# A change to a kernel

A Trainium2 kernel in raw Bass. Each change is traced through the code before it is run; then its result is given, and at the end why.

## The inputs

From the reference program:

~~~python
D_MODEL = 1024
BATCH = 1
SEQ = 256
DEPTH = 1
DEC_BATCH = 8
DEC_SEQ = 4
PAST_LEN = 2048
PAGE_SIZE = 128
D_MIX = D_MODEL
D_CONV = D_MIX // 2
D_POOL = D_MIX - D_CONV
CONV_HEADS = 8
CONV_W = 3
POOL_WINDOWS = (2, 4, 8, 16)
N_POOL_GROUPS = len(POOL_WINDOWS)
POOL_GROUP = D_POOL // N_POOL_GROUPS
POOL_BUF = max(POOL_WINDOWS) - 1
D_IN = 3 * D_CONV + D_POOL
N_EXPERTS = 32
TOP_K = 4
D_FF = D_MODEL
SWIGLU_LIMIT = 7.0
SWIGLU_ALPHA = 1.702
EPS = 1e-5
kernel_name = "hymba_conv_pool_moe_step"
_drawn_inputs = setup_inputs
def setup_inputs(seed: int = 0) -> dict:
    key = jax.random.key(seed)
    ks = jax.random.split(key, 20)
    f = jnp.float32
    n = lambda k, s, sc: jax.random.normal(k, s, f) * sc
    return {
        "x_prompt": n(ks[0], (BATCH, SEQ, D_MODEL), 1.0),
        "x_sample": n(ks[1], (DEC_BATCH, DEC_SEQ, D_MODEL), 1.0),
        "state_conv": n(ks[2], (DEPTH, DEC_BATCH, CONV_W - 1, D_CONV), 1.0),
        "state_pool": n(ks[3], (DEPTH, DEC_BATCH, POOL_BUF, D_POOL), 1.0),
        "norm_mix_g": 1.0 + n(ks[4], (DEPTH, D_MODEL), 0.01),
        "w_in": n(ks[5], (DEPTH, D_MODEL, D_IN), D_MODEL ** -0.5),
        "conv_w": n(ks[6], (DEPTH, CONV_W, D_CONV), CONV_W ** -0.5),
        "pool_w": n(ks[7], (DEPTH, N_POOL_GROUPS, POOL_GROUP, POOL_GROUP), POOL_GROUP ** -0.5),
        "pool_scale": 1.0 + n(ks[8], (DEPTH, D_POOL), 0.1),
        "w_out": n(ks[9], (DEPTH, D_MIX, D_MODEL), D_MIX ** -0.5),
        "norm_ffn_g": 1.0 + n(ks[10], (DEPTH, D_MODEL), 0.01),
        "router_w": n(ks[11], (DEPTH, D_MODEL, N_EXPERTS), D_MODEL ** -0.5),
        "router_b": n(ks[12], (DEPTH, N_EXPERTS), 0.01),
        "exp_w1": n(ks[13], (DEPTH, N_EXPERTS, D_MODEL, 2 * D_FF), D_MODEL ** -0.5),
        "exp_b1": n(ks[14], (DEPTH, N_EXPERTS, 2 * D_FF), 0.01),
        "exp_w2": n(ks[15], (DEPTH, N_EXPERTS, D_FF, D_MODEL), D_FF ** -0.5),
        "exp_b2": n(ks[16], (DEPTH, N_EXPERTS, D_MODEL), 0.01),
        "final_norm_g": 1.0 + n(ks[17], (D_MODEL,), 0.01),
    }
def setup_inputs(seed=0):
    import zlib
    import numpy as np
    out = dict(_drawn_inputs(seed))
    spreads = {}
    factors = {'router_b': 2.938, 'exp_b1': 8.0, 'exp_b2': 8.0, 'final_norm_g': 5.725}
    for name, (base, spread) in spreads.items():
        noise = np.random.default_rng([zlib.crc32(name.encode()), seed]).standard_normal(out[name].shape)
        drawn = base * np.exp(spread * noise) if base else spread * noise
        out[name] = __import__('jax').numpy.asarray(drawn.astype(out[name].dtype))
    for name, factor in factors.items():
        out[name] = (out[name] * factor).astype(out[name].dtype)
    return out
~~~

## The kernel

This version passes the check below. Parts that the changes do not touch are left out, as marked.

~~~python
from contextlib import ExitStack
import concourse.bass as bass
from concourse import mybir
F32 = mybir.dt.float32
F32R = mybir.dt.float32r
I32 = mybir.dt.int32
U32 = mybir.dt.uint32
ALU = mybir.AluOpType
ACT = mybir.ActivationFunctionType
AX = mybir.AxisListType
P = 128
BANK = 512
# ... lines 13 to 18 left out
SLOTS = 64
# ... lines 20 to 23 left out
        self.sem, self.base, self.n = sem, 0, 0
    def inc(self, instruction, by=1):
# ... lines 26 to 29 left out
def hybrid_moe_layer(nc, x_prompt, x_sample, state_conv, state_pool, norm_mix_g, w_in, conv_w,
# ... lines 31 to 33 left out
    _, NP, D = x_prompt.shape
    NB, NT, _ = x_sample.shape
    NS = NB * NT
# ... lines 37 to 39 left out
    E = router_w.shape[2]
    F = exp_w2.shape[2]
    KD = D // P
    KC = DC // P
    NTILE = (T + P - 1) // P
    rows = [min(P, T - P * t) for t in range(NTILE)]
# ... lines 46 to 55 left out
    CY = CL - CB
    ctx = ExitStack()
    with ctx:
        def sb(name, shape, dt=F32):
            return ctx.enter_context(nc.sbuf_tensor(name, shape, dt))
        def sem(name):
            return ctx.enter_context(nc.semaphore(name))
        ring = sb("ring", [P, UNITS, 2, CHUNK])
        ring_at = nc.sbuf_base - 4 * UNITS * 2 * CHUNK
# ... lines 65 to 70 stand in the diff
        bias_at = nc.sbuf_base - 4 * 3 * BANK
# ... lines 72 to 78 stand in the diff
        pick_table = sb("pick_table", [P, E + 2])
        pick_logits = sb("pick_logits", [P, E + 1])
        ident = sb("ident", [P, P])
        before = sb("before", [P, P])
        ones = sb("ones", [P, P])
        slot_id = sb("slot_id", [P, SLOTS])
        vecs = sb("vecs", [P, 5 * KD])
        router_g = sb("router_g", [P, KD, E])
        bias_e = sb("bias_e", [P, E])
# ... lines 88 to 92 left out
        rms = sb("rms", [P, 3, NTILE])
# ... lines 94 to 99 left out
        combine = sb("combine", [P, NTILE, E + 2])
        rank = sb("rank", [P, NTILE, E + 2])
# ... lines 102 to 105 left out
        psum = ctx.enter_context(nc.psum_tensor("psum", [P, 8, BANK], F32))
# ... lines 107 to 147 left out
        z_pool_parts = nc.alloc_sbuf_tensor_at("z_pool_parts", [P, NG, 2 * T], F32R, offset=ring_at + 4 * (back_half + KD * D + KC * CL))
        bias_parts = nc.alloc_sbuf_tensor_at("bias_parts", [P, 3, BANK], F32R, offset=bias_at)
        extra = flat_work[:, 6 * D:8 * D]
# ... lines 151 to 153 left out
        gain_rows = extra[0:KD // 2, 1536:1536 + 2 * P]
        cache_rows = extra[:, 1024:1024 + DC]
        bias_high = [nc.alloc_sbuf_tensor_at(f"bias_high{i}", [P, BANK], F32R, offset=work_at + 4 * own)
# ... lines 157 to 164 stand in the diff
        z_conv = flat_h[:, 0:KC * T].rearrange("p (k n) -> p k n", k=KC)
        z_conv_parts = nc.alloc_sbuf_tensor_at("z_conv_parts", [P, KC, 2 * T], F32R, offset=work_at + 4 * KC * T)
        HIGH, LOW = slice(0, T), slice(T, 2 * T)
        OUT_BLOCKS = [(k, n) for ks in (range(KC, KD), range(KC)) for n in range(YN) for k in ks]
        IN_BLOCKS = 4 * KD
        conv_rows = sum_a[0:NB * CB].rearrange("p k n -> p (k n)")[:, 0:DC]
        pool_rows = sum_b[0:NB * PB].rearrange("p k n -> p (k n)")[:, 0:DPL]
        last_at = 6 * D + 768
        last_v = last_at + KC * NB * CB
        last_s = last_v + NG * PB
        u_last = flat_work[:, last_at:last_v].rearrange("p (k n) -> p k n", k=KC)
        v_first = flat_work[:, last_v:last_s].rearrange("p (k n) -> p k n", k=NG)
        v_last = flat_work[:, last_s:last_s + NG * NS].rearrange("p (k n) -> p k n", k=NG)
# ... lines 178 to 184 stand in the diff
            return (m + KC) % KD
        FINAL_DVE = ((0, 0), (2, 1), (0, 1))
        FINAL_ACT = ((1, 0), (1, 1), (2, 0))
        LAST_BANKS = (6, 7, 2, 3, 4, 5)
# ... lines 189 to 195 stand in the diff
        FIRST_SQUARES, LAST_SQUARES = NTILE, 3 * NTILE
        G_MIX, CONV_W, SCALE, G_FFN = 0, KD, KD + 3 * KC, 2 * KD + 2 * KC
# ... lines 198 to 222 left out
        cache_stored = sem("cache_stored")
# ... lines 224 to 256 left out
        x_rest_copied = sem("x_rest_copied")
        cache_ready = sem("cache_ready")
        shifted_ready = sem("shifted_ready")
        exp_ready = sem("exp_ready")
        mask_ready = sem("mask_ready")
# ... lines 262 to 267 stand in the diff
        bias_high_ready = sem("bias_high_ready")
        bias_step = sem("bias_step")
        first_ready = sem("first_ready")
        first_read = sem("first_read")
# ... lines 272 to 274 left out
        gated_ready = sem("gated_ready")
        g_ready = sem("g_ready")
# ... lines 277 to 298 left out
        final_act = sem("final_act")
        final_dve = sem("final_dve")
        block = ctx.enter_context(nc.Block())
        def gather_order(h, b):
            return (0, 1) if isinstance(h, int) and h + b == 1 else (1, 0)
        def lows_on_pool(c):
            return c + 1 - sum(own <= c for own in LOW_ON_DVE)
        def tails(v, begin, end, pad):
            return v[:, :, begin:end].rearrange("p k (b t) -> p k b t", b=NB)[:, :, :, pad:pad + NT]
        def samples(v):
            return v[:, :, NP:T].rearrange("p k (b t) -> p k b t", b=NB)
        def natural(v, a):
            return v.rearrange("p (a q j) -> p a q j", a=a, j=2)
        def permuted(v, a):
            return v.rearrange("p (a j q) -> p a q j", a=a, j=2)
        def reg(engine, value, top):
            return value if isinstance(value, int) else engine.snap(value, min_val=0, max_val=top)
# ... lines 316 to 326 left out
        def _(sp):
            nc.sync.dma_start(x_acc[0:NS, 2, :], x_sample.rearrange("b t d -> (b t) d")).then_inc(x_landed[2], 16)
            nc.sync.dma_start(x_acc[:, 0, :], x_prompt[0][0:P, :]).then_inc(x_landed[0], 16)
            nc.sync.dma_start(x_acc[:, 1, :], x_prompt[0][P:2 * P, :]).then_inc(x_landed[1], 16)
            for j, col in enumerate(IN_COLUMNS):
                w_in_cols = w_in[0][:, col * DC:(col + 1) * DC].rearrange("(k p) n -> p k n", p=P)
                if j == 0:
# ... lines 334 to 337 left out
                    for src, at_row in ((conv_w[0].rearrange("w (k c) -> (w k) c", c=P), CONV_W),
                                        (pool_scale[0].rearrange("(k c) -> k c", c=P), SCALE),
                                        (norm_ffn_g[0].rearrange("(k c) -> k c", c=P), G_FFN)):
                        nc.sync.dma_start(vec_rows[at_row:at_row + src.shape[0], :], src).then_inc(vecs_landed, 16)
# ... lines 342 to 347 left out
            for part in range(2):
                for c in range(W1N):
                    row = 2 * E * (c % 2) + E * part
                    nc.sync.dma_start(bias_rows[row:row + E, c // 2, :],
                                      exp_b1[0][:, c * BANK:(c + 1) * BANK]).then_inc(bias_landed, 16)
                for c in range(YN):
                    row = 2 * E * c + E * part
                    nc.sync.dma_start(bias_rows[row:row + E, 2, :],
                                      exp_b2[0][:, c * BANK:(c + 1) * BANK]).then_inc(bias_landed, 16)
# ... lines 357 to 430 left out
            def store_half(t, n):
                own = slice(n * BANK, (n + 1) * BANK)
                nc.sync.dma_start(y_prompt[0][t * P:(t + 1) * P, own], x_norm[:, t, own]).then_inc(stored, 16)
# ... lines 434 to 441 left out
            nc.sync.dma_start(y_sample.rearrange("b t d -> (b t) d"), x_norm[0:NS, 2, :]).then_inc(stored, 16)
# ... lines 443 to 445 left out
        def _(pe):
            mm = nc.tensor.matmul
# ... lines 448 to 465 left out
            for j in range(4):
# ... lines 467 to 474 left out
                for k in range(KD):
                    if j == 0 and k == 0:
                        pe.wait_ge(x_low_ready, 1)
                    elif j == 0:
# ... lines 479 to 484 left out
                        if k == 7:
# ... lines 486 to 500 left out
                            nc.tensor.transpose(psum[:, 2, 0:4 * KD], vec_rows[:], ident[0:4 * KD, 0:4 * KD]).then_inc(front_t, 1)
# ... lines 502 to 517 left out
                    if KD * j + k in LOW_ON_DVE:
                        pe.wait_ge(dve_low_ready, LOW_ON_DVE.index(KD * j + k) + 1)
# ... lines 520 to 592 left out
            def add_b1(h, b, banks=range(W1N)):
                pe.wait_ge(picked_b1, 2 * h + b + 1)
                for c in banks:
                    own = slice(2 * E * (c % 2), 2 * E * (c % 2 + 1))
                    mm(psum[:, c, :], pick_b1[own], bias_parts[own, c // 2, :], start=True, stop=False,
                       skip_group_check=True)
            def add_b2(h, b, y_bank=4):
                pe.wait_ge(picked_b2, 2 * h + b)
                for c in range(YN):
# ... lines 602 to 627 stand in the diff
                    for k in range(4):
                        at_col = (4 * c + k) * P
                        last = nc.tensor.transpose(psum[:, 6 + c, k * P:(k + 1) * P],
                                                   gathered_rows[:, at_col:at_col + P], ident[:])
                    last.then_inc(gt_ready, 1)
            def turn_back(h, b):
                pe.wait_ge(gated_ready, 2 * h + b + 1)
# ... lines 635 to 645 left out
            def turn_caches():
# ... lines 647 to 649 left out
                for i in range(KC):
                    own = slice(i * P, (i + 1) * P)
# ... lines 652 to 656 left out
            def first_product(h, b, i, j, first=False, late=False):
# ... lines 658 to 660 left out
                    pe.wait_ge(landed[slot], 96 * h + 32 * (at_unit // UNITS + 1))
                for c in range(W1N):
                    if late and c == W1N - 1:
# ... lines 664 to 670 stand in the diff
                    last.then_inc(used, 1)
            def second_product(h, b, at_unit, i, h8=None, thirds=False, y_bank=4, between=None):
                slot = at_unit % UNITS
# ... lines 674 to 696 left out
            def spread_tile(h, b, j):
# ... lines 698 to 707 left out
                mm(psum[0:rows[t], 6 + j % 2, :], z, y_low[:, c, :], start=False, stop=True).then_inc(spread, 1)
            def period(h, b, first=False, spreads=True, final=False):
                direct = first and isinstance(h, int)
                second = isinstance(h, int) and h + b == 1
                if not direct:
# ... lines 713 to 715 left out
                else:
                    add_b1(h, b, (2,))
# ... lines 718 to 726 stand in the diff
                        elif not first:
                            pe.wait_ge(h_t_read, 4 * h + 2 * b)
                        turn_back(h, b)
                    for j in range(2):
# ... lines 731 to 739 stand in the diff
                    if second and i == 1:
                        turn_caches()
# ... lines 742 to 753 left out
            def last_tile(h8, j, bank, start):
# ... lines 755 to 757 left out
                mm(psum[0:rows[t], bank, :], z, y_low[:, c, :], start=False, stop=True).then_inc(spread, 1)
# ... lines 759 to 781 left out
            def round_of(r):
                h0 = reg(nc.tensor, r * HALF, ROUNDS * HALF)
                if isinstance(r, int):
                    pe.wait_ge(bias_step, 6)
                    pe.wait_ge(x_half_copied, 2)
                    pe.wait_ge(x_norm_ready, 2)
                    add_b1(0, 0, range(2))
                    keep_awake(3, ident[:], bank=7)
                    pe.wait_ge(x_norm_ready, NTILE)
# ... lines 791 to 816 left out
        def _(act):
            A = nc.scalar.activation
# ... lines 819 to 825 left out
            def high_parts(first, end):
                for c in range(first, end):
# ... lines 828 to 846 left out
                    A(w_high[:, c % 3, :], block, ACT.Copy).then_inc(w_high_ready, 1)
            def high_x(first, end):
                for k in range(first, end):
                    act.wait_ge(x_t_ready, k + 1)
                    A(x_parts[:, 0, k, :], psum[:, k % 4, 0:T], ACT.Copy,
                      scale=vecs[:, G_MIX + k:G_MIX + k + 1]).then_inc(x_high_ready, 1)
# ... lines 853 to 874 left out
            for g in range(NG):
                A(z_pool_parts[:, g, HIGH], psum[:, 4 + g, 0:T], ACT.Copy,
                  scale=vecs[:, SCALE + g:SCALE + g + 1]).then_inc(z_pool_high_ready, 1)
            high_parts(IN_BLOCKS, IN_BLOCKS + 2)
            for i in range(3 + NB):
# ... lines 880 to 882 left out
                if i < 9:
                    part, q = divmod(i, 3)
                    if q == 0:
                        A(bias_high[part][:], bias_rows[:, part, :], ACT.Copy).then_inc(bias_high_ready, 1)
                    else:
                        if q == 1:
                            act.wait_ge(bias_high_ready, part + 1)
                        own = slice(2 * E * (q - 1), 2 * E * (q - 1) + E)
# ... lines 891 to 894 left out
            for m in range(KD):
# ... lines 896 to 898 left out
                A(x1_sq[:, m, :], x1_t[:, m, :], ACT.Square).then_inc(x1_sq_ready, 1)
            act.wait_ge(logit_parts_ready, 1)
            A(logit_parts, psum[:, 7, 0:T], ACT.Copy).then_inc(logit_parts_read, 1)
            def copy_half(t):
                act.wait_ge(x1_turned, t + 1)
                A(x_acc[0:rows[t], t, 0:BANK], psum[0:rows[t], TURNED_BANKS[0][t], :], ACT.Copy).then_inc(x_half_copied, 1)
            def norm_x(n, t):
                A(permuted(x_norm[0:rows[t], t, n * BANK:(n + 1) * BANK], 2),
                  natural(psum[0:rows[t], TURNED_BANKS[n][t], :], 2), ACT.Copy,
                  scale=rms[0:rows[t], 1, t:t + 1]).then_inc(x_norm_ready, 1)
# ... lines 909 to 912 left out
            norm_x(0, 0)
            act.wait_ge(shifted_ready, 1)
            A(shifted[:], shifted[:], ACT.Exp).then_inc(exp_ready, 1)
# ... lines 916 to 932 stand in the diff
                    act.wait_ge(g_ready, 4 * h + 2 * b + i - 1)
                    A(gathered_rows[:, c * BANK:(c + 1) * BANK], psum[:, 6 + c, :], ACT.Copy).then_inc(g_read, 1)
            def copy_gathered_t(h, b):
# ... lines 936 to 942 stand in the diff
                    act.wait_ge(h_t_ready, 4 * h + 2 * b + c - 1)
                    A(h_t[:, 4 * c:4 * c + 4], psum[:, 6 + c, :], ACT.Copy).then_inc(h_t_read, 1)
            def copy_caches():
                act.wait_ge(cache_ready, 1)
                for at_row, n in ((0, CB), (32, NB * CB), (64, PB), (96, NS)):
                    last = A(cache_rows[at_row:at_row + n], psum[at_row:at_row + n, CACHE_BANK, :], ACT.Copy)
                last.then_inc(cache_read, 1)
            def sigmoids(h, b):
                for c in range(2):
                    act.wait_ge(gate_ready, 4 * h + 2 * b + c + 1)
                    A(sig[:, c, :], gate_act[:, c, :], ACT.Sigmoid, scale=SWIGLU_ALPHA).then_inc(sig_ready, 1)
            def high_y(h, b, at_used, y_bank=4):
                for c in range(YN):
# ... lines 956 to 959 left out
                    A(y_high[:, c, :], psum[:, y_bank + c, :], ACT.Copy, scale=gate_of[:, 1 - b:2 - b]).then_inc(y_high_ready, 1)
            def period(h, b, first=False, final=False):
                if not first:
                    copy_hidden_t(h, b)
# ... lines 964 to 969 stand in the diff
                if not first:
                    act.wait_ge(back_read, 2 * h + b)
# ... lines 972 to 974 left out
                act.wait_ge(back_read, 2 * h8)
                high_y(h8, 0, 12 * h8, y_bank=0)
# ... lines 977 to 984 stand in the diff
                    copy_gathered_t(h0, 0)
                period(h0, 0, first=True)
# ... lines 987 to 1000 left out
            for j in LAST_ORDER:
                c, t = divmod(j, NTILE)
                own = (slice(0, rows[t]), t, slice(c * BANK, (c + 1) * BANK))
                if j in LAST_ADDS:
                    act.wait_ge(last_added, LAST_ADDS.index(j) + 1)
                    src = x_acc[own]
                else:
                    act.wait_ge(spread, 12 * h8 - 5 + j)
                    src = psum[0:NS, LAST_BANKS[j], :]
# ... lines 1010 to 1013 left out
            for i, (t, n) in enumerate(FINAL_ACT):
# ... lines 1015 to 1018 left out
                own = (slice(0, rows[t]), t, slice(n * BANK, (n + 1) * BANK))
                A(x_norm[own], x_norm[own], ACT.Copy, scale=rms[0:rows[t], 2, t:t + 1]).then_inc(final_act, 1)
            act.wait_ge(final_dve, len(FINAL_DVE))
            nc.scalar.dma_start(y_prompt[0][0:P, BANK:2 * BANK], x_norm[:, 0, BANK:2 * BANK]).then_inc(stored, 16)
        @block.vector
        def _(dve):
# ... lines 1025 to 1060 left out
            def low_x(k):
                dve.wait_ge(x_high_ready, k + 1)
                V.scalar_tensor_tensor(out=x_parts[:, 1, k, :], in0=psum[:, k % 4, 0:T],
                                       scalar=vecs[:, G_MIX + k:G_MIX + k + 1],
                                       in1=x_parts[:, 0, k, :].bitcast(F32), op0=ALU.mult,
                                       op1=ALU.subtract).then_inc(x_low_ready, 1)
            def raw_x(k):
                V.tensor_copy(x_raw[:, k, :], psum[:, k % 4, 0:T]).then_inc(x_raw_ready, 1)
            def low_part(c):
                dve.wait_ge(w_high_ready, c + 1)
                V.tensor_tensor(w_low[:, c // KD, c % KD, :], w_in_sb[:, c // KD, c % KD, :],
                                w_high[:, c % 3, :].bitcast(F32), ALU.subtract).then_inc(dve_low_ready, 1)
# ... lines 1073 to 1086 left out
            V.tensor_copy(u_pad[:, :, CS:CL].rearrange("p k (b t) -> p k b t", b=NB)[:, :, :, 0:CB],
                          psum[:, 0, 0:KC * NB * CB].rearrange("p (k b t) -> p k b t", k=KC, b=NB)).then_inc(front_t_read, 1)
            V.tensor_copy(v_pad[:, :, PS:PL].rearrange("p k (b t) -> p k b t", b=NB)[:, :, :, 0:PB],
                          psum[:, 1, :].rearrange("p (k n) -> p k n", k=NG)[:, :, 0:NB * PB]
                          .rearrange("p k (b t) -> p k b t", b=NB)).then_inc(front_t_read, 1)
# ... lines 1092 to 1097 left out
            then(V.tensor_copy(rms_b[:, NP:T], psum[:, 6, T:T + NS]))
            V.tensor_tensor(rms_sq, rms_b, rms_b, ALU.mult).then_inc(rms_b_ready, 1)
# ... lines 1100 to 1102 left out
            rms_s = rms_b[:, NP:T].rearrange("p (b t) -> p b t", b=NB).unsqueeze(1).to_broadcast([P, KC, NB, NT])
            V.tensor_tensor(v_pad[:, :, PB:PB + NP], psum[:, 4:8, 0:NP], over_heads(rms_b[:, 0:NP]), ALU.mult)
            V.tensor_tensor(tails(v_pad, PS, PL, PB), samples(psum[:, 4:8, :]), rms_s, ALU.mult).then_inc(proj_read, 1)
# ... lines 1106 to 1112 stand in the diff
            for g in range(NG):
                last = V.tensor_tensor(sums[g][:, g, PB:PB + 16], sums[g][:, g, PB:PB + 16], fix[:, g, :], ALU.mult)
            then(last)
            for g, w in enumerate(WINDOWS):
                last = V.scalar_tensor_tensor(out=p_t[:, g, PB:PL], in0=sums[g][:, g, PB:PL], scalar=1.0 / w,
                                              in1=v_pad[:, g, PB:PL], op0=ALU.mult, op1=ALU.subtract)
            last.then_inc(pooled, 1)
            dve.wait_ge(w_mix_used, 2 * KD)
            V.tensor_tensor(c_gate, psum[:, 0:4, 0:T], rms_sq.unsqueeze(1).to_broadcast([P, KC, T]),
                            ALU.mult).then_inc(proj_read, 1)
            dve.wait_ge(proj_read, 2)
            V.tensor_copy(v_first, v_pad[:, :, NP:NP + PB])
            V.tensor_copy(v_last.rearrange("p k (b t) -> p k b t", b=NB), tails(v_pad, PS, PL, PB)).then_inc(last_ready, 1)
            dve.wait_ge(w_mix_used, 3 * KD)
            V.tensor_tensor(u_pad[:, :, CB:CB + NP], psum[:, 4:8, 0:NP], c_gate[:, :, 0:NP], ALU.mult)
            V.tensor_tensor(tails(u_pad, CS, CL, CB), samples(psum[:, 4:8, :]), samples(c_gate), ALU.mult).then_inc(proj_read, 1)
            dve.wait_ge(proj_read, 3)
            for w in range(3):
                for j in range(KC):
                    wcol = vecs[:, CONV_W + KC * w + j:CONV_W + KC * w + j + 1]
                    src = u_pad[:, j, w:w + CY]
# ... lines 1134 to 1141 left out
            for g in range(NG):
                dve.wait_ge(z_pool_high_ready, g + 1)
                V.scalar_tensor_tensor(out=z_pool_parts[:, g, LOW], in0=psum[:, 4 + g, 0:T],
                                       scalar=vecs[:, SCALE + g:SCALE + g + 1],
                                       in1=z_pool_parts[:, g, HIGH].bitcast(F32),
                                       op0=ALU.mult, op1=ALU.subtract).then_inc(z_pool_low_ready, 1)
            dve.wait_ge(w_mix_used, IN_BLOCKS)
            V.tensor_tensor(z_conv[:, :, 0:NP], psum[:, 0:4, 0:NP], conv_y[:, :, 0:NP], ALU.mult)
            V.tensor_tensor(samples(z_conv), samples(psum[:, 0:4, :]), tails(conv_y, CS, CL, 0), ALU.mult).then_inc(z_conv_made, 1)
# ... lines 1151 to 1153 left out
            V.tensor_tensor(z_conv_parts[:, :, LOW], z_conv, z_conv_parts[:, :, HIGH].bitcast(F32),
                            ALU.subtract).then_inc(z_conv_low_ready, 1)
            V.tensor_copy(u_first, u_pad[:, :, NP:NP + CB])
            V.tensor_copy(u_last.rearrange("p k (b t) -> p k b t", b=NB), tails(u_pad, CS, CL, CB)[:, :, :, NT - CB:NT]).then_inc(last_ready, 1)
# ... lines 1158 to 1162 left out
            for i in range(3):
                dve.wait_ge(bias_high_ready, i + 1)
                for q in (1, 3):
                    own = slice(E * q, E * (q + 1))
# ... lines 1167 to 1175 left out
            def own(table, pair):
                return table[:, :, bass.ds(pair * 2, 2)].unsqueeze(3).to_broadcast([P, NTILE, 2, SLOTS])
            def build_place(h, b, pair):
                if not (isinstance(h, int) and h + b == 0):
                    dve.wait_ge(gated_ready, 2 * h + b)
                ids = slot_id[:].unsqueeze(1).unsqueeze(1).to_broadcast([P, NTILE, 2, SLOTS])
                V.tensor_tensor(place[:], ids, own(rank, pair), ALU.is_equal).then_inc(place_ready, 1)
# ... lines 1183 to 1196 left out
            V.tensor_tensor(shifted[:], logits[:, :, 0:E], top8[:, :, 0:1].to_broadcast([P, NTILE, E]),
                            ALU.subtract).then_inc(shifted_ready, 1)
# ... lines 1199 to 1210 left out
            then(V.scalar_tensor_tensor(out=rank[:, :, 0:E],
                                        in0=psum[:, 3, 256:256 + NTILE * E].rearrange("p (t e) -> p t e", t=NTILE),
                                        scalar=1.0, in1=mask[:, 0:NTILE, :], op0=ALU.add, op1=ALU.mult))
# ... lines 1214 to 1218 left out
            V.tensor_tensor(combine[:, :, 0:E], combine[:, :, 0:E], denom[:].unsqueeze(2).to_broadcast([P, NTILE, E]),
                            ALU.mult).then_inc(combine_ready, 1)
# ... lines 1221 to 1227 stand in the diff
                V.tensor_tensor(x_acc[0:rows[t], t, c * BANK:(c + 1) * BANK],
                                x_acc[0:rows[t], t, c * BANK:(c + 1) * BANK],
# ... lines 1230 to 1234 left out
            def activate(h, b, at_used):
# ... lines 1236 to 1241 left out
                for c in range(2):
                    dve.wait_ge(sig_ready, 4 * h + 2 * b + c + 1)
                    V.tensor_tensor(sig[:, c, :], gate_act[:, c, :], sig[:, c, :], ALU.mult).then_inc(glu_ready, 1)
                for c in range(2):
                    dve.wait_ge(glu_ready, 4 * h + 2 * b + c + 1)
                    dve.wait_ge(lin_ready, 4 * h + 2 * b + c + 1)
                    V.scalar_tensor_tensor(out=gate_act[:, c, :].rearrange("p (j q) -> p q j", j=4),
                                           in0=psum[:, 2 + c, :].rearrange("p (q j) -> p q j", j=4), scalar=1.0,
                                           in1=sig[:, c, :].rearrange("p (q j) -> p q j", j=4),
                                           op0=ALU.add, op1=ALU.mult).then_inc(h_ready, 1)
            def low_y(h, b, y_bank=4):
                for c in range(YN):
                    dve.wait_ge(y_high_ready, 4 * h + 2 * b - 1 + c)
                    V.scalar_tensor_tensor(out=y_low[:, c, :], in0=psum[:, y_bank + c, :], scalar=gate_of[:, 1 - b:2 - b],
                                           in1=y_high[:, c, :].bitcast(F32), op0=ALU.mult,
                                           op1=ALU.subtract).then_inc(y_low_ready, 1)
            def period(h, b, pair, first=False, spreads=True, final=False):
# ... lines 1259 to 1261 left out
                        add_spread(h, b, j)
                if not final:
# ... lines 1264 to 1270 stand in the diff
                copy_back(h, b)
                if not final:
                    build_gated(h + b, 1 - b, pair + 1)
                if not first:
                    V.tensor_copy(pick_b2[:], picked(pair - 1)).then_inc(picked_b2, 1)
                activate(h, b, 12 * h + (8 if b else 4 if first else 2))
# ... lines 1277 to 1284 stand in the diff
                for j in range(YN * NTILE):
                    add_spread(h8, 0, j)
                low_y(h8, 0, y_bank=0)
                for j in LAST_ADDS if end else range(YN * NTILE):
# ... lines 1289 to 1293 left out
                    own = x_acc[0:rows[t], t, c * BANK:(c + 1) * BANK]
                    V.tensor_tensor(own, own, psum[0:rows[t], LAST_BANKS[j], :], ALU.add).then_inc(last_added, 1)
            def round_of(r):
                h0 = reg(nc.vector, r * HALF, ROUNDS * HALF)
                if not isinstance(r, int):
                    finish(h0)
                    V.tensor_copy(pick_b1[:], picked(0)).then_inc(picked_b1, 1)
                    V.tensor_scalar(slot_id[:], slot_id[:], float(SLOTS), None, ALU.add).then_inc(slot_step, 1)
# ... lines 1302 to 1304 left out
                if isinstance(r, int):
                    dve.wait_ge(most_read, 1)
                    then(V.tensor_scalar(more_f[:], most[:], float(SLOTS), None, ALU.is_gt))
                    for r_more in range(2, ROUNDS):
# ... lines 1309 to 1316 stand in the diff
                period(h0, 1, 1, spreads=False)
                with nc.vector.Fori(1, HALF - 1) as m:
# ... lines 1319 to 1330 left out
            dve.wait_ge(squares, FIRST_SQUARES + LAST_ORDER.index(2) + 1)
            V.tensor_tensor(x_norm[0:NS, 2, 0:BANK], psum[0:NS, LAST_BANKS[2], :], gain[0:NS, 0:BANK],
                            ALU.mult).then_inc(sample_gained, 1)
# ... lines 1334 to 1337 left out
            for t, n in FINAL_DVE:
                own = (slice(0, rows[t]), t, slice(n * BANK, (n + 1) * BANK))
                V.scalar_tensor_tensor(out=x_norm[own], in0=x_acc[own], scalar=rms[0:rows[t], 2, t:t + 1],
                                       in1=gain[own[0], own[2]], op0=ALU.mult, op1=ALU.mult).then_inc(final_dve, 1)
        @block.gpsimd
        def _(pool):
# ... lines 1344 to 1357 left out
            def first_rms():
# ... lines 1359 to 1361 left out
                G.tensor_tensor(rms[:, 0, :], rms[:, 0, :], half[:], ALU.pow).then_inc(rms_ready, 1)
            for c in range(4 * KD):
# ... lines 1364 to 1368 left out
                G.tensor_tensor(w_low[:, c // KD, c % KD, :], w_in_sb[:, c // KD, c % KD, :],
                                w_high[:, c % 3, :].bitcast(F32), ALU.subtract).then_inc(w_low_ready, 1)
            for c, (k, n) in enumerate(OUT_BLOCKS, IN_BLOCKS):
                cols = slice(n * BANK, (n + 1) * BANK)
                pool.wait_ge(w_high_ready, c + 1)
                G.tensor_tensor(w_out_low[:, k, cols], w_out_sb[:, k, cols], w_high[:, c % 3, :].bitcast(F32),
                                ALU.subtract).then_inc(w_low_ready, 1)
            pool.wait_ge(mean_ready, 1)
            G.tensor_tensor(rms[:, 1, :], rms[:, 1, :], half[:], ALU.pow).then_inc(rms_ready, 1)
            pool.wait_ge(cache_read, 1)
            nc.gpsimd.dma_start(new_conv_prompt[0, 0], cache_rows[0:CB]).then_inc(cache_stored, 16)
            nc.gpsimd.dma_start(new_conv_sample[0].rearrange("b j c -> (b j) c"),
                                cache_rows[32:32 + NB * CB]).then_inc(cache_stored, 16)
            nc.gpsimd.dma_start(new_pool_prompt[0, 0], cache_rows[64:64 + PB]).then_inc(cache_stored, 16)
            for b in range(NB):
                nc.gpsimd.dma_start(new_pool_sample[0, b, PB - NT:PB, :],
                                    cache_rows[96 + b * NT:96 + (b + 1) * NT]).then_inc(cache_stored, 16)
            pool.wait_ge(g_final_landed, 16)
            for t, n in GAINED:
                pool.wait_ge(last_added, LAST_ADDS.index(NTILE * n + t) + 1)
                own = (slice(0, rows[t]), t, slice(n * BANK, (n + 1) * BANK))
                G.tensor_tensor(x_norm[own], x_acc[own], gain[own[0], own[2]], ALU.mult).then_inc(gained, 1)
            pool.wait_ge(rms_ready, 3)
            G.tensor_tensor(rms[:, 2, :], rms[:, 2, :], half[:], ALU.pow).then_inc(rms_ready, 1)
# ... lines 1393 to 1412 left out
~~~

## The check

Each version is built for the chip and then run in the instruction-level simulator with its race detector on. The run must end, and the outputs must be finite and agree with the reference within bounds. A version can fail by a data race, a semaphore race, a deadlock, NaN or inf, wrong values, a read of memory that it has not written, or a refusal by the build. The simulator fills memory that was never written with NaN and refuses most reads of bytes that still belong to an earlier tile.

## Change 1, to the kernel above

~~~diff
--- before.py
+++ after.py
@@ -65,6 +65,7 @@
         back_half = 2 * 2 * CHUNK
         x_acc = sb("x_acc", [P, NTILE, D])
         x_norm = sb("x_norm", [P, NTILE, D])
+        x_norm_at = nc.sbuf_base - 4 * NTILE * D
         work = sb("work", [P, 8, D])
         work_at = nc.sbuf_base - 4 * 8 * D
         bias_rows = sb("bias_rows", [P, 3, BANK])
@@ -72,7 +73,7 @@
         gain = sb("gain", [P, D])
         back = sb("back", [P, 2, T], F32R)
         gate_of = sb("gate_of", [P, 2])
-        place = sb("place", [P, NTILE, 2, SLOTS])
+        place = sb("place", [P, NTILE, 2, SLOTS], F32R)
         gated = sb("gated", [P, NTILE, 2, SLOTS])
         pick_b1 = sb("pick_b1", [P, 2, SLOTS], F32R)
         pick_b2 = sb("pick_b2", [P, 2, SLOTS], F32R)
@@ -157,8 +158,10 @@
                      for i, own in enumerate((2 * 2 * KC * T - KC * T, 2 * 2 * KC * T - KC * T + BANK, 6 * D + 1536))]
         gate_act = work[:, 0, :].rearrange("p (b n) -> p b n", b=2)
         sig = work[:, 1, :].rearrange("p (b n) -> p b n", b=2)
-        gathered_rows = work[:, 2, :]
-        gathered_t = work[:, 3:5, :].rearrange("p s (k e n) -> p s k e n", k=KD, e=2)
+        x_high = nc.alloc_sbuf_tensor_at("x_high", [P, 2, D], F32R, offset=work_at + 4 * 2 * D)
+        x_low = nc.alloc_sbuf_tensor_at("x_low", [P, NTILE, D], F32R, offset=x_norm_at)
+        gathered_t = work[:, 4, :].rearrange("p (k e n) -> p k e n", k=KD, e=2)
+        gathered_rows = work[:, 7, :]
         h_t = work[:, 5, :].rearrange("p (k e n) -> p k e n", k=KD, e=2)
         y_high = nc.alloc_sbuf_tensor_at("y_high", [P, YN, BANK], F32R, offset=work_at + 4 * 6 * D)
         y_low = nc.alloc_sbuf_tensor_at("y_low", [P, YN, BANK], F32R, offset=work_at + 4 * 7 * D)
@@ -178,7 +181,7 @@
         u_first = ramp[:, 0:KC * CB].rearrange("p (k n) -> p k n", k=KC)
         assert last_s + NG * NS <= 6 * D + 1024
         squared = (w2_flat[:, conv_at:conv_at + D], gain[:], w2_flat[:, conv_at:conv_at + D])
-        LOW_ON_DVE = (0, 14)
+        LOW_ON_DVE = (0,)
         IN_COLUMNS = (3, 1, 2, 0)
         IN_BANKS = (4, 0, 4, 0)
         def mix_bank(m):
@@ -189,7 +192,7 @@
         LAST_ADDS = (0, 1, 3, 4, 5)
         LAST_ORDER = (0, 2, 1, 3, 4, 5)
         GAINED = ((1, 0), (1, 1))
-        FIRST_BANKS = (7, 3, 6, 4, 5, 7, 4, 5)
+        FIRST_BANKS = (7, 3, 6, 4)
         CACHE_BANK = 5
         TURNED_BANKS = ((0, 1, 2), (4, 5, 6))
         REST_ORDER = (2, 0, 1)
@@ -262,6 +265,11 @@
         ranks_ready = sem("ranks_ready")
         combine_ready = sem("combine_ready")
         x_norm_ready = sem("x_norm_ready")
+        x_high_made = sem("x_high_made")
+        x_low_made = sem("x_low_made")
+        right_ready = sem("right_ready")
+        right_read = sem("right_read")
+        right_t_ready = sem("right_t_ready")
         most_read = sem("most_read")
         counts_ready = sem("counts_ready")
         g_final_landed = sem("g_final_landed")
@@ -602,26 +610,41 @@
                     own = slice(2 * E * c, 2 * E * (c + 1))
                     mm(psum[:, y_bank + c, :], pick_b2[own], bias_parts[own, 2, :], start=True, stop=False,
                        skip_group_check=True)
+            def gather_half(c):
+                own = slice(c * BANK, (c + 1) * BANK)
+                for t in range(2):
+                    mm(psum[:, 6 + c, :], place[:, t], x_high[:, t, own], start=(t == 0), stop=False)
+                for t in range(2):
+                    mm(psum[:, 6 + c, :], place[:, t], x_low[:, t, own], start=False, stop=False)
+                return mm(psum[:, 6 + c, :], place[0:2 * NS, 2], x_low[0:2 * NS, 2, own], start=False, stop=True)
             def gather(h, b):
                 pe.wait_ge(place_ready, 2 * h + b + 1)
+                if isinstance(h, int) and h + b == 1:
+                    pe.wait_ge(x_low_made, 2 * NTILE)
                 for c in gather_order(h, b):
                     if c == 0:
                         pe.wait_ge(back_read, 2 * h + b)
-                    for t in range(NTILE):
-                        last = mm(psum[:, 6 + c, :], place[0:rows[t], t], x_norm[0:rows[t], t, c * BANK:(c + 1) * BANK],
-                                  start=(t == 0), stop=(t == NTILE - 1))
-                    last.then_inc(g_ready, 1)
+                    gather_half(c).then_inc(g_ready, 1)
             def gather_first(k):
                 if k >= 2:
                     turned = min(k - 1, NTILE)
                     pe.wait_ge(x_norm_ready, NTILE + turned)
                     pe.wait_ge(x_rest_copied, turned)
-                if FIRST_BANKS[k] in FIRST_BANKS[:k]:
-                    pe.wait_ge(first_read, FIRST_BANKS.index(FIRST_BANKS[k]) + 1)
                 for t in range(NTILE):
                     last = mm(psum[:, FIRST_BANKS[k], 0:P], x_norm[0:rows[t], t, k * P:(k + 1) * P],
-                              place[0:rows[t], t], start=(t == 0), stop=(t == NTILE - 1))
+                              place[0:rows[t], t].bitcast(F32), start=(t == 0), stop=(t == NTILE - 1))
                 last.then_inc(first_ready, 1)
+            def gather_right():
+                pe.wait_ge(x_rest_copied, NTILE)
+                pe.wait_ge(x_low_made, NTILE)
+                pe.wait_ge(first_read, 1)
+                gather_half(1).then_inc(right_ready, 1)
+            def turn_right():
+                pe.wait_ge(right_read, 1)
+                for k in range(4):
+                    last = nc.tensor.transpose(psum[:, 7, k * P:(k + 1) * P],
+                                               gathered_rows[:, BANK + k * P:BANK + (k + 1) * P], ident[:])
+                last.then_inc(right_t_ready, 1)
             def turn_gathered(h, b):
                 for c in range(2):
                     pe.wait_ge(g_read, 4 * h + 2 * b)
@@ -664,7 +687,7 @@
                         pe.wait_ge(first_read, 2)
                         add_b1(h, b, (c,))
                     for e in range(2):
-                        last = mm(psum[e * SLOTS:(e + 1) * SLOTS, c, :], gathered_t[:, b, 2 * i + j, e, :],
+                        last = mm(psum[e * SLOTS:(e + 1) * SLOTS, c, :], gathered_t[:, 2 * i + j, e, :],
                                   ring_w1[:, slot, e, j, c * BANK:(c + 1) * BANK],
                                   start=False, stop=(i == 3 and j == 1), skip_group_check=True)
                 if j == 1:
@@ -718,9 +741,9 @@
                 if not (first or second):
                     turn_hidden(h, b)
                 for i in range(4):
-                    if direct and i > 0:
-                        gather_first(2 * i)
-                        gather_first(2 * i + 1)
+                    if direct and i == 1:
+                        gather_first(2)
+                        gather_first(3)
                     if i == 2:
                         if spreads:
                             pe.wait_ge(spread_read, 12 * h + 6 * b - 6)
@@ -731,9 +754,13 @@
                         if direct:
                             pe.wait_ge(first_read, 2 * i + j + 1)
                         first_product(h, b, i, j, first, late=direct and i + j == 0)
+                        if direct and i == 1 and j == 0:
+                            gather_right()
                         if spreads and 2 * i + j < 3:
                             spread_tile(h, b, 4 * i + 2 * j)
                             spread_tile(h, b, 4 * i + 2 * j + 1)
+                    if direct and i == 1:
+                        turn_right()
                     if second and i == 0:
                         pe.wait_ge(gt_read, 2)
                         turn_hidden(h, b)
@@ -916,17 +943,23 @@
             norm_x(0, 1)
             norm_x(0, 2)
             copy_half(2)
-            def gain_gathered(b, k, src):
-                return A(gathered_t[:, b, k], src.rearrange("p (e n) -> p e n", e=2), ACT.Copy,
+            def gain_gathered(k, src):
+                return A(gathered_t[:, k], src.rearrange("p (e n) -> p e n", e=2), ACT.Copy,
                          scale=vecs[:, G_OWN + k:G_OWN + k + 1])
             def copy_first(k):
                 act.wait_ge(first_ready, k + 1)
-                gain_gathered(0, k, psum[:, FIRST_BANKS[k], 0:P]).then_inc(first_read, 1)
+                gain_gathered(k, psum[:, FIRST_BANKS[k], 0:P]).then_inc(first_read, 1)
             copy_first(0)
             copy_first(1)
             for i, t in enumerate(REST_ORDER):
                 act.wait_ge(x1_turned, NTILE + 1 + i)
-                norm_x(1, t)
+                high = x_low[NS:2 * NS, 2, BANK:D] if t == 2 else x_high[:, t, BANK:D]
+                A(permuted(high, 2), natural(psum[0:rows[t], TURNED_BANKS[1][t], :], 2), ACT.Copy,
+                  scale=rms[0:rows[t], 1, t:t + 1]).then_inc(x_norm_ready, 1)
+            for t in REST_ORDER:
+                act.wait_ge(x_norm_ready, t + 1)
+                high = x_low[NS:2 * NS, 2, 0:BANK] if t == 2 else x_high[:, t, 0:BANK]
+                A(high, x_norm[0:rows[t], t, 0:BANK], ACT.Copy).then_inc(x_high_made, 1)
             nc.scalar.dma_start(gain[:], final_norm_g[None, :].to_broadcast([P, D])).then_inc(g_final_landed, 16)
             def copy_gathered(h, b):
                 for i, c in enumerate(gather_order(h, b)):
@@ -936,7 +969,7 @@
                 for c in range(2):
                     act.wait_ge(gt_ready, 4 * h + 2 * b + c - 1)
                     for k in range(4):
-                        last = gain_gathered(b, 4 * c + k, psum[:, 6 + c, k * P:(k + 1) * P])
+                        last = gain_gathered(4 * c + k, psum[:, 6 + c, k * P:(k + 1) * P])
                     last.then_inc(gt_read, 1)
             def copy_hidden_t(h, b):
                 for c in range(2):
@@ -964,6 +997,8 @@
                 if isinstance(h, int) and h + b == 1:
                     copy_caches()
                 sigmoids(h, b)
+                if isinstance(h, int) and h + b == 1:
+                    act.wait_ge(cache_stored, 16 * (3 + NB))
                 if not final:
                     copy_gathered(h + b, 1 - b)
                     copy_gathered_t(h + b, 1 - b)
@@ -977,8 +1012,13 @@
             def round_of(r):
                 h0 = reg(nc.scalar, r * HALF, ROUNDS * HALF)
                 if isinstance(r, int):
-                    for k in range(2, KD):
-                        copy_first(k)
+                    copy_first(2)
+                    copy_first(3)
+                    act.wait_ge(right_ready, 1)
+                    A(gathered_rows[:, BANK:D], psum[:, 7, :], ACT.Copy).then_inc(right_read, 1)
+                    act.wait_ge(right_t_ready, 1)
+                    for k in range(4):
+                        gain_gathered(4 + k, psum[:, 7, k * P:(k + 1) * P]).then_inc(first_read, 1)
                 else:
                     finish(h0)
                     copy_gathered(h0, 0)
@@ -1106,7 +1146,6 @@
             dve.wait_ge(proj_read, 1)
             then(V.tensor_tensor(sum_a[:, :, 1:PL], v_pad[:, :, 1:PL], v_pad[:, :, 0:PL - 1], ALU.add))
             then(V.tensor_tensor(sum_b[:, 1:4, 3:PL], sum_a[:, 1:4, 3:PL], sum_a[:, 1:4, 1:PL - 2], ALU.add))
-            low_part(LOW_ON_DVE[1])
             then(V.tensor_tensor(sum_a[:, 2:4, 7:PL], sum_b[:, 2:4, 7:PL], sum_b[:, 2:4, 3:PL - 4], ALU.add))
             then(V.tensor_tensor(sum_b[:, 3, 15:PL], sum_a[:, 3, 15:PL], sum_a[:, 3, 7:PL - 8], ALU.add))
             sums = (sum_a, sum_b, sum_a, sum_b)
@@ -1221,7 +1260,7 @@
             dve.wait_ge(combine_ready, 1)
             def build_gated(h, b, pair):
                 dve.wait_ge(place_ready, 2 * h + b + 1)
-                V.tensor_tensor(gated[:], place[:], own(combine, pair), ALU.mult).then_inc(gated_ready, 1)
+                V.tensor_tensor(gated[:], place[:].bitcast(F32), own(combine, pair), ALU.mult).then_inc(gated_ready, 1)
             def add_spread(h, b, j):
                 c, t = divmod(j, NTILE)
                 dve.wait_ge(spread, 12 * h + 6 * b - 11 + j)
@@ -1264,7 +1303,13 @@
                     dve.wait_ge(used, at_first)
                     V.tensor_copy(pick_b1[:], picked(pair + 1)).then_inc(picked_b1, 1)
                     if first and isinstance(h, int):
-                        dve.wait_ge(first_ready, KD)
+                        dve.wait_ge(first_ready, 4)
+                        for i, t in enumerate(REST_ORDER):
+                            dve.wait_ge(x_high_made, i + 1)
+                            high = x_low[NS:2 * NS, 2, 0:BANK] if t == 2 else x_high[:, t, 0:BANK]
+                            V.tensor_tensor(x_low[0:rows[t], t, 0:BANK], x_norm[0:rows[t], t, 0:BANK],
+                                            high.bitcast(F32), ALU.subtract).then_inc(x_low_made, 1)
+                        dve.wait_ge(right_ready, 1)
                     else:
                         dve.wait_ge(g_ready, 4 * h + 2 * b)
                     build_place(h + b, 1 - b, pair + 1)
@@ -1277,8 +1322,6 @@
                 if final:
                     dve.wait_ge(used, 12 * h + 9)
                     V.tensor_copy(pick_b2[:], picked(PAIRS - 1)).then_inc(picked_b2, 1)
-                if isinstance(h, int) and h + b == 1:
-                    dve.wait_ge(cache_stored, 16 * (3 + NB))
                 if not first:
                     low_y(h, b)
             def finish(h8, end=False):
@@ -1309,8 +1352,18 @@
                         then(V.scalar_tensor_tensor(out=more_f[:], in0=most[:], scalar=float(r_more * SLOTS),
                                                     in1=more_f[:], op0=ALU.is_gt, op1=ALU.add))
                     V.tensor_copy(more_i[:], more_f[:]).then_inc(counts_ready, 1)
+                    V.tensor_copy(place[NS:2 * NS, 2], place[0:NS, 2].bitcast(F32))
+                    V.tensor_copy(rank[NS:2 * NS, 2, 0:E], rank[0:NS, 2, 0:E])
                     for i, t in enumerate(REST_ORDER):
                         dve.wait_ge(x_norm_ready, NTILE + 1 + i)
+                        high = x_low[NS:2 * NS, 2, BANK:D] if t == 2 else x_high[:, t, BANK:D]
+                        for a in range(2):
+                            last = V.scalar_tensor_tensor(
+                                out=permuted(x_low[0:rows[t], t, BANK:D], 2)[:, a],
+                                in0=natural(psum[0:rows[t], TURNED_BANKS[1][t], :], 2)[:, a],
+                                scalar=rms[0:rows[t], 1, t:t + 1], in1=permuted(high.bitcast(F32), 2)[:, a],
+                                op0=ALU.mult, op1=ALU.subtract)
+                        last.then_inc(x_low_made, 1)
                         V.tensor_copy(x_acc[0:rows[t], t, BANK:2 * BANK],
                                       psum[0:rows[t], TURNED_BANKS[1][t], :]).then_inc(x_rest_copied, 1)
                 period(h0, 0, 0, first=True, spreads=False)
~~~

### Trace

1. Hunks in order.
- `x_norm_at` records the address of x_norm. `place` becomes F32R at the same size.
- `x_high` (F32R) overlays work[2:4]. `x_low` (F32R) overlays all of x_norm. `gathered_t` is single-buffered in work[4]. `gathered_rows` moves to work[7].
- `LOW_ON_DVE` drops 14, and the matching `low_part` goes.
- `FIRST_BANKS` shrinks to (7, 3, 6, 4). Five semaphores are added: x_high_made, x_low_made, right_ready, right_read, right_t_ready.
- PE: `gather_half`, a new `gather`, `gather_first` with a bitcast, `gather_right`, `turn_right`, and new call places.
- ACT: high parts, `gain_gathered` without b, a moved `cache_stored` wait, and the first round rewritten.
- DVE: copies of `place` and `rank` into partitions NS:2*NS of tile 2, low-part subtractions, and waits on first_ready 4 and right_ready.

2. Sizes. T = 256 + 32 = 288, so NTILE = 3 and rows = [128, 128, 32]; NS = 8 * 4 = 32. Tile 2 keeps its low part on partitions 0:32 and its high part on 32:64 of x_low. `place[0:2 * NS, 2]` contracts over 64 partitions, so both parts meet the same placement if rows 32:64 of place repeat rows 0:32. `V.tensor_copy(place[NS:2 * NS, 2], place[0:NS, 2].bitcast(F32))` does this for the first pair. The copy into `rank[NS:2 * NS, 2, 0:E]` does it for all later pairs. The arithmetic closes.

3. Are those copies ordered before PE reads? `gather_right` waits `x_low_made, NTILE`. DVE raises these increments with instructions that follow both copies on its queue. The next `build_place` waits `right_ready, 1`, which PE raises after that gather, so place is not overwritten early. The same chain puts the rank copy before the read in `build_place`.

4. Are the low parts of the left half in time? PE `gather_first(0..3)` reads x_norm columns 0:512 only (k * 128, k = 0..3). DVE overwrites them after `first_ready, 4`, and also after `x_high_made, i + 1`, so ACT has read each tile first. Both loops use REST_ORDER = (2, 0, 1), so count 1 means tile 2, count 2 tile 0 and count 3 tile 1. PE `gather(0, 1)` waits `x_low_made, 2 * NTILE` = 6: three right halves and three left. The counts agree.

5. Are the operands of these DVE subtractions legal? Left half, i = 0, t = 2: `high = x_low[NS:2 * NS, 2, 0:BANK]`, which starts at partition 32. The instruction is `V.tensor_tensor(x_low[0:rows[t], t, 0:BANK], x_norm[0:rows[t], t, 0:BANK], high.bitcast(F32), ALU.subtract)`. in0 starts at partition 0 in SBUF and in1 at partition 32 in SBUF. Both are tensor inputs of one VectorE instruction, in quadrants 0 and 1. The Trainium skill's VectorE page states that the compiler back end compares the start partitions of the SBUF inputs of `tensor_tensor` and `scalar_tensor_tensor`, and refuses them with NCC_IBIR297 when they differ. No branch gives tile 2 another form: the conditional expression is what selects the partition-32 view.

6. Right half, t = 2: `in0=natural(psum[0:rows[t], ...])` is in PSUM, so the two tensor inputs do not share a memory. However `scalar=rms[0:rows[t], 1, t:t + 1]` is an SBUF pointer scalar starting at partition 0, while in1 is `x_low[NS:2 * NS, 2, BANK:D]`, starting at 32. The same rule includes the pointer scalar for `scalar_tensor_tensor`. This is a second mismatch, once per a in range(2). For t = 0 and 1, high is `x_high[:, t, ...]` from partition 0, so those are legal.

7. Do the one-input moves across partitions fall under that rule? ACT writes x_low[32:64] from psum[0:32] and from x_norm[0:32]. Those have one tensor input, with an output in another quadrant. The DVE copies of place and rank likewise have one input. The rule compares inputs, so these four are not touched by it.

8. PE operands: place and x_high/x_low are all F32R, and `gather_first` bitcasts place back to F32 beside F32 x_norm. Each gather half writes 512 columns, one bank. K = 64 starts at partition 0 for both operands. The dtypes match.

9. Memory overlays. `cache_rows` is extra[:, 1024:1536], which is work[7] columns 0:512, the left half of the new gathered_rows. ACT now waits `cache_stored, 16 * (3 + NB)` = 176 before `copy_gathered` in period (0, 1); 3 + 8 DMAs give 176. The wait removed from DVE guarded y_low at the same place; `low_y` waits y_high_ready, which ACT raises after its own wait, so that stays covered. `gathered_rows[:, BANK:D]` overlays bias_high[2] (6D + 1536); PE has passed `bias_step, 6` before the gather that raises right_ready.

10. y_low also lies on work[7]. Within a period ACT fills gathered_rows and waits gt_ready before `high_y`, so the transposes have read before `low_y` writes. In the other direction the place of `gather` after the spread tiles is in lines left out; nothing is claimed there.

11. First-round semaphores. first_read gets 4 from copy_first 0..3 and 4 from the right half, total 8; PE's `first_read, 2 * i + j + 1` tops at 8. gather_right comes after the product i = 1, j = 0, needing x_low_made 3, which DVE raises in round_of before its period. turn_right waits right_read, which ACT raises after copy_first(2) and (3); PE has issued gather_first(2) and (3), which these wait for, before. No cycle appears. The Pool lines that take over block 14 are left out.

12. Weighing. The data flow, counts and overlays that are printed hold. The tile-2 subtractions pair SBUF inputs at partitions 0 and 32, certain on every schedule and met at build, before any simulation. The forecast is a refusal by the build over the start partitions of VectorE inputs.

Verdict before the run: the build refuses it (chance of passing: 7 in 100).

### Result

The version failed with a data race.

~~~text
RaceCondition: Serialization hazard (Vector (DVE) instruction with SBUF inputs in different quadrants then Vector (DVE) read through the second SBUF read interface): the earlier instruction is DVE instruction #166 and engine DVE is only synchronized with DVE instructions through #161 when the current instruction issues; the earlier instruction's two SBUF tensor inputs start in different quadrants (groups of 32 partitions), the current one has two SBUF tensor inputs or may run in a two-port perf mode (trn2: and reads a quadrant of the earlier one's second input), and the engine does not wait until it is empty before any instruction after the earlier one, the current one included: it can hang.
Earlier instruction:
I-4910 : DVE TensorTensor wait:S[x_high_made]>=1 out=[dt.float32r@x_low_59_set+2048:[[3072, 32], [1, 512]]] in=[dt.float32@x_norm_set+2048:[[3072, 32], [1, 512]], dt.float32@x_low_59_set+100352:[[3072, 32], [1, 512]]] op=AluOpType.subtract  update:S[x_low_made]++1
Current instruction:
I-4912 : DVE TensorTensor wait:S[x_high_made]>=2 out=[dt.float32r@x_low_59_set:[[3072, 128], [1, 512]]] in=[dt.float32@x_norm_set:[[3072, 128], [1, 512]], dt.float32@x_high_58_set:[[2048, 128], [1, 512]]] op=AluOpType.subtract  update:S[x_low_made]++1
~~~

## Trying a fix

I-4910 is the left-half subtraction of tile 2, first in REST_ORDER. Its in0, `x_norm[0:rows[t], t, 0:BANK]`, starts at partition 0. Its in1, `x_low[NS:2 * NS, 2, 0:BANK]`, starts at 100352 = 32 * 3072 + 2048, partition 32. I-4912, tile 0, has two SBUF inputs; its second, `x_high`, spans all 128 partitions and so shares quadrant 1. It waits only `x_high_made` 2, an ACT count, so DVE may not have finished I-4910: the two can hang. The added left-half loop set this off. Step 5 saw the mixed quadrants, but foretold a refusal that did not come. A repair must wait for I-4910 itself. Three right-half increments precede it, so its own is `x_low_made` number NTILE + 1 = 4. The right-half pair has only one SBUF tensor input, so it is not such an earlier instruction.

~~~diff
--- before.py
+++ after.py
@@ -1307,4 +1307,6 @@
                         for i, t in enumerate(REST_ORDER):
                             dve.wait_ge(x_high_made, i + 1)
+                            if i > 0:
+                                dve.wait_ge(x_low_made, NTILE + i)
                             high = x_low[NS:2 * NS, 2, 0:BANK] if t == 2 else x_high[:, t, 0:BANK]
                             V.tensor_tensor(x_low[0:rows[t], t, 0:BANK], x_norm[0:rows[t], t, 0:BANK],
~~~

Before tile 0, DVE waits for count 4, which only the finished tile-2 subtraction can supply; tile 1 waits for 5. All counted increments come from earlier DVE instructions, so no cycle arises, and the total of 6 that PE awaits is unchanged. The operands still start in different quadrants, which leaves the NCC_IBIR297 rule a risk, though this run reached simulation. The likelier danger is a second race that this one hid, around the reused work[7] or single-buffered `gathered_t`. Chance of passing: 69 in 100.

The patched version passed the check.

The run confirms that the wait for count 4 removes the reported hazard; the version was not run on a chip. It takes away the condition for the hang, but the wait for 5 before tile 1 is extra order. "A repair must wait for I-4910 itself" is false: inputs starting in one quadrant would also do. The right-half tile-2 `scalar_tensor_tensor`, with `rms` at partition 0 and in1 at 32, still breaks the back end's start-partition rule.

## Why change 1 failed

The Trainium skill's VectorE hang model decides the case. On trn2 the pair can hang when the later instruction is not behind a wait on the earlier one, a DRAIN or a held instruction, and their reads through the second SBUF interface share a quadrant. Here the later subtraction is not held: both its inputs and its output start in quadrant 0, where the first input and the output of the earlier one start. Before the change there was no left-half subtraction, so this pair did not exist.

A chip could hang too, by that model. The page also says the compiler back end refuses a `tensor_tensor` with such inputs (NCC_IBIR297); this check's build let it through to the simulator, so page and result differ there.

The trace in hindsight. Step 5 found the right instruction and the unequal start partitions, but took the back end's refusal as what this check's build would do, and step 12 called that certain. The same VectorE page gives a hang model, which step 5 never applied. Step 4 had already named tile 0 as the next trip, and the diff gives its second input as `x_high[:, t, 0:BANK]`, from partition 0 over all partitions. Testing held() and the shared quadrant on those two subtractions shows an unprotected pair, since `dve.wait_ge(x_high_made, i + 1)` waits for ScalarE only.

Step 6 called the right-half form a second mismatch under the build rule. The build did not refuse it. It is also no first half of a hang pair, because `in0` is in PSUM and only one tensor input is in SBUF. The page's refusal does count a pointer scalar, so page and result differ there too. The patched version keeps both tile-2 forms as they were and adds only waits.

To carry over. When a change makes a VectorE instruction read two SBUF tensors that start in different quadrants, look at the following VectorE instructions, up to the first held one or an explicit DRAIN, for a two-SBUF-input or two-port one that is not held, is not behind a wait on the first, and whose read through the second SBUF interface shares a quadrant with the first one's second input; a wait on another engine's semaphore does not by itself cover it.
